# A change to a kernel

A Trainium2 kernel in Tile. Each change is traced through the code before it is run; then its result is given, and at the end why.

## The inputs

From the reference program:

~~~python
D_MODEL = 1024
BATCH = 1
SEQ = 512
DEPTH = 2
GRID_W = 64
N_MEM = 256
HEAD_DIM = 64
NA_HEADS = 6
NA_KH = 8
NA_KW = 16
DIL_PAIRS = ((128, 1), (512, 4), (2048, 16))
DIL_HEADS_PER_GROUP = 2
DIL_HEADS = 6
MEM_HEADS = 4
D_A = 384
D_B = 384
D_B_OUT = 128
D_M = 256
N_BRANCH = 3
D_IN = 3 * D_A + 3 * D_B + D_M + N_BRANCH * D_MODEL
D_FF = 2816
CONV_W = 3
Q_BLOCK = 128
RMS_EPS = 1e-6
NEG_INF = -1e30
kernel_name = 'hybrid_na_dilated_mem_encoder'
_drawn_inputs = setup_inputs
def setup_inputs(seed: int = 0) -> dict:
    key = jax.random.key(seed)
    ks = jax.random.split(key, 20)
    f32 = jnp.float32
    def nrm(k, shape, scale):
        return jax.random.normal(k, shape, f32) * scale
    def gain(k, shape):
        return 1.0 + 0.05 * jax.random.normal(k, shape, f32)
    return {
        'x': nrm(ks[0], (BATCH, SEQ, D_MODEL), 1.0),
        'mem': nrm(ks[1], (BATCH, N_MEM, D_MODEL), 1.0),
        'mem_norm_g': gain(ks[2], (D_MODEL,)),
        'g_pre_mix': gain(ks[3], (DEPTH, D_MODEL)),
        'w_in': nrm(ks[4], (DEPTH, D_MODEL, D_IN), D_MODEL ** -0.5),
        'rpb_na': nrm(ks[5], (DEPTH, NA_HEADS, 2 * NA_KH - 1, 2 * NA_KW - 1), 0.5),
        'w_mem_kv': nrm(ks[6], (DEPTH, D_MODEL, 2 * D_M), D_MODEL ** -0.5),
        'b_gate': nrm(ks[7], (DEPTH, N_BRANCH, D_MODEL), 0.1),
        'w_br_a': nrm(ks[8], (DEPTH, D_A, D_MODEL), D_A ** -0.5),
        'w_br_b': nrm(ks[9], (DEPTH, D_B_OUT, D_MODEL), D_B_OUT ** -0.5),
        'w_br_m': nrm(ks[10], (DEPTH, D_M, D_MODEL), D_M ** -0.5),
        'w_out': nrm(ks[11], (DEPTH, D_MODEL, D_MODEL), D_MODEL ** -0.5),
        'g_post_mix': gain(ks[12], (DEPTH, D_MODEL)),
        'g_pre_ffn': gain(ks[13], (DEPTH, D_MODEL)),
        'w_up': nrm(ks[14], (DEPTH, D_MODEL, 2 * D_FF), D_MODEL ** -0.5),
        'conv_w': nrm(ks[15], (DEPTH, CONV_W, 2 * D_FF), CONV_W ** -0.5),
        'conv_b': nrm(ks[16], (DEPTH, 2 * D_FF), 0.02),
        'w_down': nrm(ks[17], (DEPTH, D_FF, D_MODEL), D_FF ** -0.5),
        'g_post_ffn': gain(ks[18], (DEPTH, D_MODEL)),
    }
def setup_inputs(seed=0):
    import zlib
    import numpy as np
    out = dict(_drawn_inputs(seed))
    spreads = {}
    factors = {}
    for name, (base, spread) in spreads.items():
        noise = np.random.default_rng([zlib.crc32(name.encode()), seed]).standard_normal(out[name].shape)
        drawn = base * np.exp(spread * noise) if base else spread * noise
        out[name] = __import__('jax').numpy.asarray(drawn.astype(out[name].dtype))
    for name, factor in factors.items():
        out[name] = (out[name] * factor).astype(out[name].dtype)
    return out
~~~

## The kernel

This version passes the check below.

~~~python
import heapq
import concourse.bass as bass
import concourse.tile as tile
from concourse import mybir
from concourse._compat import with_exitstack
F32 = mybir.dt.float32
F32R = mybir.dt.float32r
AF = mybir.ActivationFunctionType
ALU = mybir.AluOpType
AX = mybir.AxisListType
D_MODEL = 1024
SEQ = 512
GRID_W = 64
N_MEM = 256
NA_HEADS = 6
MEM_HEADS = 4
D_FF = 2816
KD = D_MODEL // 128
NIN = 44
NFF = D_FF // 128
RMS_EPS = 1e-6
BIG = 1e30
HALVES = (slice(0, 256), slice(256, 512))
FULL = slice(0, 512)
FIRST = (0, 3, 6, 1, 4, 7)
ORDER = mybir.DependencyInfo(mybir.DependencyClass.NoSync, mybir.DependencyReason.DATA)
V_PRE, V_POST, V_PREF, V_POSTF, V_BG, V_CW, V_CB = 0, 8, 16, 24, 32, 56, 188
V_N = 232
LAT_QK, LAT_SM, LAT_T = 1.0, 4.5, 1.5
STEP_A, STEP_B, STEP_M = 9.0, 12.0, 8.0
class Woven:
    def __init__(self, tc):
        self.tc, self.nc = tc, tc.nc
        self.clk, self.seq = 0.0, 0
        self.jobs, self.waiting, self.flags = [], [], set()
        self.prev, self.busy = None, False
    def pe(self, inst, cost):
        ins = inst.ins
        if self.prev is not None:
            self.tc.add_manual_dep(ins, self.prev.name, ORDER, reason="issue order")
        self.prev = ins
        self.clk += cost
    def spawn(self, gen, delay=0.0):
        self.seq += 1
        heapq.heappush(self.jobs, (self.clk + delay, self.seq, gen))
    def _step(self):
        due, _, gen = heapq.heappop(self.jobs)
        self.clk = max(self.clk, due)
        self.busy = True
        got = next(gen, None)
        self.busy = False
        if got is None:
            return
        if isinstance(got, str):
            if got in self.flags:
                self.spawn(gen)
            else:
                self.waiting.append((got, gen))
        else:
            self.spawn(gen, got)
    def tick(self):
        while not self.busy and self.jobs and self.jobs[0][0] <= self.clk:
            self._step()
    def give(self, flag):
        self.flags.add(flag)
        for f, gen in [w for w in self.waiting if w[0] == flag]:
            self.spawn(gen)
        self.waiting = [w for w in self.waiting if w[0] != flag]
    def need(self, *flags):
        for f in flags:
            while f not in self.flags:
                self._step()
@with_exitstack
def tile_hybrid_encoder(ctx, tc, xT, memT, memg, vecs, rpb, w_in, w_kv, w_bra, w_brb, w_brm,
                        w_out, w_up, w_down, c_ident, c_mask, c_tab0, c_tab1, out):
    nc = tc.nc
    depth = w_in.shape[0]
    const = ctx.enter_context(tc.tile_pool(name="const", bufs=1))
    wp = ctx.enter_context(tc.tile_pool(name="wp", bufs=3))
    mp = ctx.enter_context(tc.tile_pool(name="mp", bufs=38))
    hp = ctx.enter_context(tc.tile_pool(name="hp", bufs=16))
    tp = ctx.enter_context(tc.tile_pool(name="tp", bufs=2))
    sp = ctx.enter_context(tc.tile_pool(name="sp", bufs=12))
    ps_mm = ctx.enter_context(tc.tile_pool(name="ps_mm", bufs=3, space=bass.MemoryType.PSUM))
    ps_s = ctx.enter_context(tc.tile_pool(name="ps_s", bufs=2, space=bass.MemoryType.PSUM))
    ps_t = ctx.enter_context(tc.tile_pool(name="ps_t", bufs=2, space=bass.MemoryType.PSUM))
    ps_o = ctx.enter_context(tc.tile_pool(name="ps_o", bufs=1, space=bass.MemoryType.PSUM))
    uid, last_copy = [0], [None]
    wv = Woven(tc)
    def nm(s):
        uid[0] += 1
        return f"{s}_{uid[0]}"
    def big(dt=F32R, shape=(128, 512)):
        return mp.tile(list(shape), dt, tag="m", name=nm("m"))
    def htile(dt=F32R, shape=(128, 512)):
        return hp.tile(list(shape), dt, tag="h", name=nm("h"))
    def ktile(dt=F32R, shape=(128, 512)):
        return tp.tile(list(shape), dt, tag="ka", name=nm("ka"), bufs=6)
    def ytile(shape=(128, 512)):
        return tp.tile(list(shape), F32, tag="y", name=nm("y"), bufs=8)
    def small(tag, bufs, shape=(128, 256)):
        return tp.tile(list(shape), F32, tag=tag, name=nm(tag), bufs=bufs)
    def smalls(n=2):
        return sp.tile([128, n], F32, tag="st", name=nm("st"))
    def mmbank(shape=(128, 512)):
        return ps_mm.tile(list(shape), F32, tag="mm", name=nm("mm"))
    def sbank(shape=(128, 512)):
        return ps_s.tile(list(shape), F32, tag="s", name=nm("s"))
    def tbank(shape=(128, 512)):
        return ps_t.tile(list(shape), F32, tag="pt", name=nm("pt"))
    def obank(p=64):
        return ps_o.tile([p, 512], F32, tag="o", name=nm("o"))
    def f32(ap):
        return ap.bitcast(F32)
    xs = [const.tile([128, 4, 512], F32, name=f"x{i}") for i in range(2)]
    x = [xs[k // 4][:, k % 4, :] for k in range(KD)]
    def load_x(half):
        for i in range(2):
            nc.sync.dma_start(out=xs[i][:, :, half], in_=xT[:, 4 * i:4 * i + 4, half])
    load_x(HALVES[0])
    ident = const.tile([128, 128], F32, name="ident")
    nc.scalar.dma_start(out=ident, in_=c_ident)
    vec = const.tile([128, depth, V_N], F32, name="vec")
    nc.scalar.dma_start(out=vec, in_=vecs)
    mg = const.tile([128, KD], F32, name="mg")
    nc.scalar.dma_start(out=mg, in_=memg)
    mean = const.tile([128, 1], F32, name="mean")
    nc.gpsimd.memset(mean, 1.0 / D_MODEL)
    ones = const.tile([128, 128], F32, name="ones")
    nc.gpsimd.memset(ones, 1.0)
    eps = const.tile([128, 1], F32, name="eps")
    nc.gpsimd.memset(eps, RMS_EPS)
    zero = const.tile([128, 8], F32, name="zero")
    nc.gpsimd.memset(zero, 0.0)
    mask = const.tile([128, 3, 256], F32, name="mask")
    nc.gpsimd.dma_start(out=mask, in_=c_mask)
    tab0 = const.tile([128, 2, 515], F32, name="tab0")
    nc.gpsimd.dma_start(out=tab0, in_=c_tab0)
    tab1 = const.tile([128, 2, 256], F32, name="tab1")
    nc.gpsimd.dma_start(out=tab1, in_=c_tab1)
    def split(src, hi, lo, eng=None):
        last_copy[0] = nc.scalar.copy(hi, src).ins
        (eng or nc.vector).tensor_sub(lo, src, f32(hi))
    def weights(src, K, C, slot=None, eng=None):
        raw = wp.tile([128, K, C], F32, tag="wraw", name=nm("wraw"))
        nc.sync.dma_start(out=raw, in_=src)
        if slot is None:
            hi = wp.tile([128, K, C], F32R, tag="whi", name=nm("whi"), bufs=2)
            lo = wp.tile([128, K, C], F32R, tag="wlo", name=nm("wlo"), bufs=2)
            split(raw, hi, lo, eng)
            return [(hi[:, k, :], lo[:, k, :]) for k in range(K)]
        n = 512 // C
        w = []
        for k in range(0, K, n):
            c = min(n, K - k)
            hi, lo = slot(F32R, (128, c, C)), slot(F32R, (128, c, C))
            split(raw[:, k:k + c, :], hi, lo, eng)
            w += [(hi[:, i, :], lo[:, i, :]) for i in range(c)]
        return w
    def mm(ps, a, b, first, last, cost):
        wv.pe(nc.tensor.matmul(ps, a, b, start=first, stop=last), cost)
    def mm3(ps, a, b, first, last, n=512):
        (ah, al), (bh, bl) = a, b
        cost = max(n, 256) / 2400.0
        mm(ps, ah, bh, first, False, cost)
        mm(ps, ah, bl, False, False, cost)
        mm(ps, al, bh, False, last, cost)
    def transposes(ps, srcs):
        for i, s in enumerate(srcs):
            wv.pe(nc.tensor.transpose(ps[:, 128 * i:128 * i + 128], s, ident), 0.11)
    def linear(ps, w, rhs, cols=FULL, c0=0, k0=0, total=None):
        n = len(w)
        total = total or n
        for k in range(n):
            mm3(ps, [t[:, c0:c0 + 128] for t in w[k]], [t[:, cols] for t in rhs[k0 + k]],
                k0 + k == 0, k0 + k == total - 1, cols.stop - cols.start)
            wv.tick()
    def transpose_split(srcs, slot=big):
        ps = tbank()
        transposes(ps, srcs)
        hi, lo = slot(), slot()
        split(ps, hi, lo)
        return hi, lo
    def sumsq_add(acc, src, first, slot=None):
        if first:
            nc.scalar.activation(acc, src, AF.Square)
        else:
            n = acc.shape[-1]
            sq = slot((128, 256)) if slot else small("sq2", 3) if n == 256 else small("sq", 1, (128, 512))
            nc.scalar.activation(sq, src, AF.Square)
            nc.vector.tensor_add(acc, acc, sq)
    def acctile():
        return small("acc", 2, (128, 512))
    def rstd_job(acc, n, box):
        nb = n // 128
        bank = tbank((128, n + nb))
        pr, pt = bank[:, 0:n], bank[:, n:n + nb]
        for b in range(nb):
            mm(pt[:, b:b + 1], acc[:, 128 * b:128 * b + 128], mean, True, True, 0.11)
        rs = smalls(nb)
        nc.scalar.activation(rs, pt, AF.Sqrt, bias=eps, scale=1.0)
        nc.vector.reciprocal(rs, rs)
        diag = small("h32", 4, (128, n))
        for b in range(nb):
            nc.vector.tensor_scalar_mul(diag[:, 128 * b:128 * b + 128], ident, rs[:, b:b + 1])
        yield 1.2
        mm(pr, ones, diag, True, True, n * 4 / 2400.0)
        box.append(pr)
    def normed(src, g, rs, hi, lo):
        h32 = small("h32", 4)
        nc.vector.scalar_tensor_tensor(out=h32, in0=src, scalar=g, in1=rs, op0=ALU.mult, op1=ALU.mult)
        split(h32, hi, lo)
    def pre_norm_job(l, goff, acc, hs, i):
        half, box = HALVES[i], []
        yield from rstd_job(acc[:, half], 256, box)
        for k in range(KD):
            normed(x[k][:, half], vec[:, l, goff + k:goff + k + 1], box[0], hs[k][0][:, half], hs[k][1][:, half])
        yield 1.2
        wv.give(f"h{l}.{goff}.{i}")
    def post_norm_tile(l, goff, m, ps, og, acc, cols):
        nc.scalar.activation(og[m][:, cols], ps, AF.Copy, scale=vec[:, l, goff + m:goff + m + 1])
        sumsq_add(acc[:, cols], ps, m == 0)
    def end_job(l, goff, og, acc, acc2, i, then):
        half, box = HALVES[i], []
        yield 1.4
        yield from rstd_job(acc[:, half], 256, box)
        for k in range(KD):
            nc.vector.tensor_mul(og[k][:, half], og[k][:, half], box[0])
            nc.vector.tensor_add(x[k][:, half], x[k][:, half], og[k][:, half])
            if acc2 is not None:
                sumsq_add(acc2[:, half], x[k][:, half], k == 0)
            else:
                nc.sync.dma_start(out=out[:, k, half], in_=x[k][:, half])
        if then is not None:
            yield 9.0
            yield from then(i)
    def h_tiles():
        return [(htile(), htile()) for _ in range(KD)]
    def mem_norm_job(l, hm, slot):
        raws = []
        for k2 in range(KD // 2):
            t = slot(F32, (128, 2, N_MEM))
            nc.scalar.dma_start(out=t, in_=memT[:, 2 * k2:2 * k2 + 2, :])
            raws += [t[:, 0, :], t[:, 1, :]]
        acc = small("h32", 4)
        for k in range(KD):
            sumsq_add(acc, raws[k], k == 0)
        yield 14.0
        box = []
        yield from rstd_job(acc, N_MEM, box)
        for k in range(KD):
            t = slot(F32R, (128, 2, N_MEM))
            normed(raws[k], mg[:, k:k + 1], box[0], t[:, 0, :], t[:, 1, :])
            hm.append((t[:, 0, :], t[:, 1, :]))
        yield 1.2
        wv.give(f"mem{l}")
    def mem_v_job(l, ps, vm):
        vT = small("h32", 4)
        nc.scalar.copy(vT, ps)
        yield 0.7
        pt = tbank((128, 2, 128))
        transposes(pt.rearrange("p a b -> p (a b)"), [vT[:, 128 * j:128 * j + 128] for j in range(2)])
        t = big(F32R, (128, 2, 2, 128))
        split(pt, t[:, 0], t[:, 1])
        vm.append(t)
        wv.give(f"vm{l}.{len(vm)}")
    def mem_kv(l, hm, km, vm):
        wv.need(f"mem{l}")
        for m in range(4):
            w = weights(w_kv[l, m], KD, 128)
            ps = mmbank((128, N_MEM))
            linear(ps, w, hm, slice(0, N_MEM))
            if m < 2:
                t = big(F32R, (128, 2, N_MEM))
                split(ps, t[:, 0, :], t[:, 1, :])
                km.append(t)
            else:
                wv.spawn(mem_v_job(l, ps, vm), 0.5)
    def group_weights(srcs, engs):
        return [weights(s, KD, 128, big, e) for s, e in zip(srcs, engs)]
    def group_banks():
        return [mmbank(), mmbank(), sbank(), sbank(), obank(128), tbank()]
    def run_group(grp, hs, half, flag):
        wv.need(flag)
        ws, pss = grp
        for i in range(0, len(ws), 2):
            for k in range(KD):
                rhs = [t[:, half] for t in hs[k]]
                for w, ps in zip(ws[i:i + 2], pss[i:i + 2]):
                    mm3(ps[:, half], w[k], rhs, k == 0, k == KD - 1, 256)
                wv.tick()
    def proj(l, m, hs):
        w = weights(w_in[l, m], KD, 128)
        ps = mmbank()
        linear(ps, w, hs)
        return ps
    def v_job(vT, vs, flag):
        yield 1.0
        vs.append(transpose_split([vT[:, 128 * j:128 * j + 128] for j in range(4)]))
        yield 1.5
        wv.give(flag)
    def softmax_rows(P, S, negmax):
        den = smalls(1)
        nc.scalar.activation(P, S, AF.Exp, bias=negmax, scale=-1.0, accum_out=den)
        nc.vector.reciprocal(den, den)
        nc.vector.tensor_scalar_mul(P, P, den)
    def a_block(ap):
        return ap.rearrange("p (i b c) -> p b i c", i=8, b=4)
    def a_q(ps, qkv):
        hi, lo = big(), big()
        v4 = lambda t: t.rearrange("p (b i c) -> p b i c", b=4, i=8)
        split(a_block(ps), v4(hi), v4(lo))
        qkv[0].append((hi, lo))
    def a_k(ps, qkv):
        kk = [ktile(F32R, (128, 528)) for _ in range(2)]
        for t in kk:
            nc.gpsimd.tensor_copy(t[:, 0:8], zero)
            nc.gpsimd.tensor_copy(t[:, 520:528], zero)
        nc.scalar.activation(kk[0][:, 8:520], ps, AF.Copy, scale=-0.125)
        nc.vector.scalar_tensor_tensor(out=kk[1][:, 8:520], in0=ps, scalar=-0.125, in1=f32(kk[0][:, 8:520]),
                                       op0=ALU.mult, op1=ALU.subtract)
        qkv[1].append(kk)
    def a_v(ps, qkv, flag):
        vT = small("vt", 1, (128, 512))
        ps3 = ps.rearrange("p (r c) -> p r c", r=8)
        vv = vT.rearrange("p (j r c) -> p j r c", j=4, r=8)
        nc.scalar.copy(vv[:, 1:4], ps3[:, :, 8:56].rearrange("p r (j c) -> p j r c", j=3))
        nc.vector.tensor_copy(vv[:, 0, :, 8:16], ps3[:, :, 0:8])
        nc.vector.tensor_copy(vv[:, 0, :, 0:8], ps3[:, :, 56:64])
        wv.spawn(v_job(vT, qkv[2], flag))
    def kwin(t, b):
        ap = t[:, 16 * b:16 * b + 480]
        return bass.AP(ap.tensor, ap.offset, [list(ap.ap[0]), [16, 2], [64, 8], [1, 16]])
    def a_bias(l, h):
        n01, n2r = ytile((128, 2, 256)), ytile((128, 2, 256))
        raw = n2r[:, 1, :]
        nc.gpsimd.dma_start(out=raw, in_=rpb[l, h])
        neg = (n01[:, 0, :], n01[:, 1, :], n01[:, 1, :], n2r[:, 0, :])
        for c, n in ((0, neg[0]), (1, neg[1]), (2, neg[3])):
            nc.gpsimd.tensor_sub(n, mask[:, c, :], raw)
        return neg
    def a_head_job(l, h, qkv, neg, oa):
        qs, ks, vs = qkv
        pr, row = h // 2, 64 * (h % 2)
        qh, ql = (t[row:row + 64, :] for t in qs[pr])
        kh, kl = (t[row:row + 64, :] for t in ks[pr])
        P = []
        for bp in range(2):
            s = sbank((128, 2, 256))
            for b2 in range(2):
                b = 2 * bp + b2
                qsl = slice(128 * b, 128 * b + 128)
                mm3(s[:, b2, :], (qh[:, qsl], ql[:, qsl]), (kwin(kh, b), kwin(kl, b)), True, True, 256)
            S = ytile((128, 2, 256))
            for b2 in range(2):
                b = 2 * bp + b2
                m = smalls(1)
                nc.vector.tensor_tensor_reduce(out=S[:, b2, :], in0=s[:, b2, :], in1=neg[b],
                                               op0=ALU.add, op1=ALU.min, accum_out=m, scale=1.0, scalar=3e38)
                softmax_rows(S[:, b2, :], S[:, b2, :], m)
                P.append(S[:, b2, :])
            yield LAT_QK if bp == 0 else LAT_SM
        vh, vl = vs[pr]
        c0, c1 = slice(0, 128), slice(128, 256)
        t0 = transpose_split([P[0][:, c0], P[3][:, c1], P[0][:, c1], P[1][:, c0]])
        yield 0.6
        t1 = transpose_split([P[1][:, c1], P[2][:, c0], P[2][:, c1], P[3][:, c0]])
        yield LAT_T
        po = obank()
        po2 = po.rearrange("p (b q) -> p b q", b=4)
        order = ((0, t0, 0, po2[:, 0:4:3, :]), (1, t0, 256, po[:, 0:256]),
                 (2, t1, 0, po[:, 128:384]), (3, t1, 256, po[:, 256:512]))
        order = (order[0], order[2], order[1], order[3])
        for j, t, off, dst in order:
            vsl = slice(128 * j + row, 128 * j + row + 64)
            rhs = [u[:, off:off + 256] for u in t]
            if j == 0:
                rhs = [u.rearrange("p (b q) -> p b q", b=2) for u in rhs]
            mm3(dst, (vh[:, vsl], vl[:, vsl]), rhs, j == 0, j == 3, 256)
        if h % 2 == 0:
            oa.append((big(), big()))
        dh, dl = oa[pr]
        src = po2.rearrange("p b (i c) -> p b i c", i=8)
        a, b_ = a_block(dh[row:row + 64, :]), a_block(dl[row:row + 64, :])
        nc.scalar.copy(a, src)
        nc.vector.tensor_sub(b_, src, f32(a))
        yield 1.5
        wv.give(f"oa{l}.{h}")
    def b_cls(ap):
        return ap.rearrange("p (j r) -> p r j", r=4)
    def r3(t):
        return t.rearrange("p (r j) -> p r j", r=4)
    def b_q(ps, qkv):
        hi, lo = big(), big()
        nc.scalar.activation(r3(hi), b_cls(ps), AF.Copy, scale=-0.125)
        nc.vector.scalar_tensor_tensor(out=r3(lo), in0=b_cls(ps), scalar=-0.125, in1=f32(r3(hi)),
                                       op0=ALU.mult, op1=ALU.subtract)
        qkv[0].append((hi, lo))
    def b_k(g, ps, qkv):
        hi, lo = big(), big()
        if g == 0:
            split(ps, hi, lo)
        else:
            split(b_cls(ps), r3(hi), r3(lo))
        qkv[1].append((hi, lo))
    def b_v(g, ps, qkv, flag):
        vT = small("vt", 1, (128, 512))
        if g == 0:
            nc.scalar.copy(vT, ps)
        else:
            nc.scalar.copy(r3(vT), b_cls(ps))
        wv.spawn(v_job(vT, qkv[2], flag))
    def b_job(l, sl, cp, qkv, po, ob):
        qs, ks, vs = qkv
        row = 64 * sl
        P, S1 = [], ytile((128, 2, 256))
        for c2 in range(2):
            r = 2 * cp + c2
            rsl = slice(128 * r, 128 * r + 128)
            S = ytile()
            s0 = sbank()
            mm3(s0, [t[row:row + 64, rsl] for t in qs[0]], [t[row:row + 64, :] for t in ks[0]], True, True)
            m0, m1 = smalls(1), smalls(1)
            nc.vector.tensor_tensor_reduce(out=S, in0=s0, in1=tab0[:, sl, 3 - r:515 - r],
                                           op0=ALU.add, op1=ALU.min, accum_out=m0, scale=1.0, scalar=3e38)
            s1 = sbank((128, 2, 128))
            for g in (1, 2):
                mm3(s1[:, g - 1, :], [t[row:row + 64, rsl] for t in qs[g]], [t[row:row + 64, rsl] for t in ks[g]],
                    True, True, 128)
            nc.vector.tensor_tensor_reduce(out=S1[:, c2, :], in0=s1.rearrange("p a b -> p (a b)"), in1=tab1[:, sl, :],
                                           op0=ALU.add, op1=ALU.min, accum_out=m1, scale=1.0, scalar=3e38)
            nc.vector.tensor_tensor(out=m0, in0=m0, in1=m1, op=ALU.min)
            d0, d1 = smalls(1), smalls(1)
            nc.scalar.activation(S, S, AF.Exp, bias=m0, scale=-1.0, accum_out=d0)
            nc.scalar.activation(S1[:, c2, :], S1[:, c2, :], AF.Exp, bias=m0, scale=-1.0, accum_out=d1)
            nc.vector.tensor_add(d0, d0, d1)
            nc.vector.reciprocal(d0, d0)
            nc.vector.tensor_scalar_mul(S, S, d0)
            nc.vector.tensor_scalar_mul(S1[:, c2, :], S1[:, c2, :], d0)
            P.append([S[:, 128 * i:128 * i + 128] for i in range(4)]
                     + [S1[:, c2, 128 * i:128 * i + 128] for i in range(2)])
            yield LAT_QK if c2 == 0 else LAT_SM
        tt = []
        for i in range(3):
            tt.append(transpose_split([P[c2][2 * i + a] for a in range(2) for c2 in range(2)]))
            yield 0.6 if i < 2 else LAT_T
        for kt in range(4):
            vsl = slice(128 * kt + row, 128 * kt + row + 64)
            off = 256 * (kt % 2)
            mm3(po[:, 256 * cp:256 * cp + 256], [t[:, vsl] for t in vs[0]], [t[:, off:off + 256] for t in tt[kt // 2]],
                kt == 0 and cp == 0, False, 256)
        for g in (1, 2):
            for c2 in range(2):
                r = 2 * cp + c2
                vsl = slice(128 * r + row, 128 * r + row + 64)
                off = 256 * (g - 1) + 128 * c2
                mm3(po[:, 128 * r:128 * r + 128], [t[:, vsl] for t in vs[g]], [t[:, off:off + 128] for t in tt[2]],
                    False, cp == 1 and g == 2 and c2 == 1, 128)
        if cp == 1:
            dh, dl = ob
            src = r3(po)
            a, b_ = b_cls(dh[row:row + 64, :]), b_cls(dl[row:row + 64, :])
            nc.scalar.copy(a, src)
            nc.vector.tensor_sub(b_, src, f32(a))
            yield 1.5
            wv.give(f"ob{l}.{sl}")
    def m_q(ps, qm):
        hi, lo = ktile(), ktile()
        nc.scalar.activation(hi, ps, AF.Copy, scale=-0.125)
        nc.vector.scalar_tensor_tensor(out=lo, in0=ps, scalar=-0.125, in1=f32(hi), op0=ALU.mult, op1=ALU.subtract)
        qm.append((hi, lo))
    def m_head_job(l, h, qm, km, vm, om):
        pr, row = h // 2, 64 * (h % 2)
        kk = [km[pr][row:row + 64, i, :] for i in range(2)]
        P = []
        for qp in range(2):
            s = sbank((128, 2, 256))
            for q2 in range(2):
                qsl = slice(128 * (2 * qp + q2), 128 * (2 * qp + q2) + 128)
                mm3(s[:, q2, :], [t[row:row + 64, qsl] for t in qm[pr]], kk, True, True, 256)
            m = smalls(2)
            nc.vector.tensor_reduce(out=m, in_=s, op=ALU.min, axis=AX.X)
            S = ytile((128, 2, 256))
            for q2 in range(2):
                softmax_rows(S[:, q2, :], s[:, q2, :], m[:, q2:q2 + 1])
                P.append(S[:, q2, :])
            yield LAT_QK if qp == 0 else LAT_SM
        tt = []
        for kt in range(2):
            tt.append(transpose_split([P[q][:, 128 * kt:128 * kt + 128] for q in range(4)]))
            yield 0.6 if kt == 0 else LAT_T
        po = obank()
        for kt in range(2):
            mm3(po, (vm[pr][:, 0, kt, row:row + 64], vm[pr][:, 1, kt, row:row + 64]), tt[kt], kt == 0, kt == 1)
        if h % 2 == 0:
            om.append((big(), big()))
        dh, dl = om[pr]
        split(po, dh[row:row + 64, :], dl[row:row + 64, :])
        yield 1.5
        wv.give(f"om{l}.{h}")
    def attention_job(l, qkva, qkvb, qm, km, vm, oa, ob, om):
        neg = a_bias(l, 0)
        for h in range(NA_HEADS):
            yield f"va{l}.{h // 2}"
            nxt = a_bias(l, h + 1) if h + 1 < NA_HEADS else None
            wv.spawn(a_head_job(l, h, qkva, neg, oa))
            neg = nxt
            yield STEP_A
        for g in range(3):
            yield f"vb{l}.{g}"
        yield f"oa{l}.5"
        ob.append((ktile(), ktile()))
        for sl in range(2):
            po = obank()
            for cp in range(2):
                wv.spawn(b_job(l, sl, cp, qkvb, po, ob[0]))
                yield STEP_B
            yield f"ob{l}.{sl}"
        yield f"qm{l}"
        for h in range(MEM_HEADS):
            wv.spawn(m_head_job(l, h, qm, km, vm, om))
            yield STEP_M
    def gated(l, br, m, hs, wbr, c0, ob, acc):
        psg = proj(l, 20 + 8 * br + m, hs)
        gs = ytile()
        c = V_BG + 8 * br + m
        nc.scalar.activation(gs, psg, AF.Sigmoid, bias=vec[:, l, c:c + 1], scale=1.0)
        psb = mmbank()
        linear(psb, wbr, ob, FULL, c0)
        if br == 0:
            nc.vector.tensor_mul(acc[m], psb, gs)
        else:
            nc.vector.tensor_mul(gs, psb, gs)
            nc.gpsimd.tensor_add(acc[m], acc[m], gs)
    def conv(l, m, ps):
        y = ytile()
        col = lambda o: vec[:, l, o + m:o + m + 1]
        nc.scalar.activation(y, ps, AF.Identity, bias=col(V_CB), scale=col(V_CW + 44))
        nc.vector.scalar_tensor_tensor(out=y[:, 1:512], in0=ps[:, 0:511], scalar=col(V_CW), in1=y[:, 1:512],
                                       op0=ALU.mult, op1=ALU.add)
        nc.vector.scalar_tensor_tensor(out=y[:, 0:511], in0=ps[:, 1:512], scalar=col(V_CW + 88), in1=y[:, 0:511],
                                       op0=ALU.mult, op1=ALU.add)
        return y
    def sublayer_end(l, goff, w_of, rhs, n_half, then):
        og = [ytile() for _ in range(KD)]
        acc = acctile()
        acc2 = acctile() if then is not None else None
        n0 = KD - n_half
        total = len(rhs)
        def one(m, ps, parts, cols):
            k0 = 0
            for w in parts:
                w = w()
                linear(ps, w, rhs, cols, 0, k0, total)
                k0 += len(w)
            post_norm_tile(l, goff, m, ps, og, acc, cols)
        for m in range(n0):
            one(m, mmbank(), w_of(m, None), FULL)
        ws = {m: [p() for p in w_of(m, m - n0)] for m in range(n0, KD)}
        for i, half in enumerate(HALVES):
            for m in (range(n0, KD) if i == 0 else range(KD - 1, n0 - 1, -1)):
                one(m, mmbank()[:, :256], [lambda w=w: w for w in ws[m]], half)
            wv.spawn(end_job(l, goff, og, acc, acc2, i, None if then is None else (lambda i: then(acc2, i))))
    V, G = nc.vector, nc.gpsimd
    acc2 = acctile()
    warm = smalls(1)
    nc.scalar.activation(warm, eps, AF.Sqrt)
    for k in range(KD):
        sumsq_add(acc2[:, HALVES[0]], x[k][:, HALVES[0]], k == 0, ytile)
    hs = h_tiles()
    wv.spawn(pre_norm_job(0, V_PRE, acc2, hs, 0))
    gw = group_weights([w_in[0, m] for m in FIRST[:2]], (V, G))
    load_x(HALVES[1])
    wv.need(f"h0.{V_PRE}.0")
    with tc.issue_after(last_copy[0]):
        for k in range(KD):
            sumsq_add(acc2[:, HALVES[1]], x[k][:, HALVES[1]], k == 0, ytile)
    wv.spawn(pre_norm_job(0, V_PRE, acc2, hs, 1), 4.0)
    gw += group_weights([w_in[0, m] for m in FIRST[2:]], (V, G, V, G))
    hm = []
    wv.spawn(mem_norm_job(0, hm, big), 6.0)
    km, vm = [], []
    for l in range(depth):
        pss = group_banks()
        for i in range(2):
            run_group((gw, pss), hs, HALVES[i], f"h{l}.{V_PRE}.{i}")
        if l == 0:
            mem_kv(l, hm, km, vm)
        qkva, qkvb, qm, oa, ob, om = ([], [], []), ([], [], []), [], [], [], []
        wv.spawn(attention_job(l, qkva, qkvb, qm, km, vm, oa, ob, om))
        for pr in range(3):
            for i, evac in enumerate((a_q, a_k, a_v)):
                ps = pss[3 * pr + i] if pr < 2 else proj(l, 3 * i + pr, hs)
                evac(ps, qkva, *([f"va{l}.{pr}"] if i == 2 else []))
        for g in range(3):
            if g > 0:
                wv.need(f"oa{l}.{2 * g - 1}")
            b_q(proj(l, 9 + g, hs), qkvb)
            b_k(g, proj(l, 12 + g, hs), qkvb)
            b_v(g, proj(l, 15 + g, hs), qkvb, f"vb{l}.{g}")
        wv.need(f"oa{l}.5")
        for i in range(2):
            m_q(proj(l, 18 + i, hs), qm)
        wv.give(f"qm{l}")
        acc = [None] * KD
        for m in range(KD):
            if m == 4:
                wv.need(f"ob{l}.1")
            acc[m] = big(F32)
            gated(l, 0, m, hs, weights(w_bra[l, m], 3, 128, big), 0, oa, acc)
        for m in range(KD):
            if m % 4 == 0:
                wb = weights(w_brb[l, m // 4], 1, 512, big)
            gated(l, 1, m, hs, wb, 128 * (m % 4), ob, acc)
        wv.need(*[f"om{l}.{h}" for h in range(MEM_HEADS)])
        ms = []
        for m in range(KD):
            if m % 2 == 0:
                wb = weights(w_brm[l, m // 2], 2, 256, big)
            gated(l, 2, m, hs, wb, 128 * (m % 2), om, acc)
            hi, lo = big(), big()
            split(acc[m], hi, lo)
            ms.append((hi, lo))
        up = (0, 22, 1, 23, 2, 24)
        hs = h_tiles()
        sublayer_end(l, V_POST, lambda m, i: [lambda: weights(w_out[l, m], KD, 128, big if i is not None and i >= 2 else None)],
                     ms, 6, lambda a, i, l=l, hs=hs: pre_norm_job(l, V_PREF, a, hs, i))
        gw = group_weights([w_up[l, m] for m in up], (G,) * 6)
        pss = group_banks()
        for i in range(2):
            run_group((gw, pss), hs, HALVES[i], f"h{l}.{V_PREF}.{i}")
        fs = []
        for j in range(NFF):
            ys = []
            for half in range(2):
                m = j + NFF * half
                if m in up:
                    ps = pss[up.index(m)]
                else:
                    w = weights(w_up[l, m], KD, 128)
                    ps = mmbank()
                    linear(ps, w, hs)
                ys.append(conv(l, m, ps))
            nc.scalar.activation(ys[0], ys[0], AF.Gelu_apprx_tanh)
            nc.vector.tensor_mul(ys[0], ys[0], ys[1])
            hi, lo = (big(), big()) if j < 19 else (ktile(), ktile())
            split(ys[0], hi, lo)
            fs.append((hi, lo))
        def w_of(m, i):
            return [lambda p0=p0, pn=pn: weights(w_down[l, m, :, p0:p0 + pn, :], pn, 128,
                                                 htile if i is not None and (i == 1 or p0 == 16) else None)
                    for p0, pn in ((0, 8), (8, 8), (16, 6))]
        if l == depth - 1:
            sublayer_end(l, V_POSTF, w_of, fs, 2, None)
            while wv.jobs:
                wv._step()
        else:
            hm, km, vm = [], [], []
            wv.spawn(mem_norm_job(l + 1, hm, htile))
            box = []
            def then(a, i, l=l, box=box):
                if i == 0:
                    box.extend(h_tiles())
                return pre_norm_job(l + 1, V_PRE, a, box, i)
            sublayer_end(l, V_POSTF, w_of, fs, 1, then)
            mem_kv(l + 1, hm, km, vm)
            gw = group_weights([w_in[l + 1, m] for m in FIRST], (G,) * 6)
            wv.need(f"h{l + 1}.{V_PRE}.0")
            hs = box
def _consts():
    import numpy as np
    f32 = np.float32
    ident = np.eye(128, dtype=f32)
    mask = np.empty((3, 128, 256), f32)
    for n, b in enumerate((0, 1, 3)):
        c = 16 * b + np.arange(16)
        kc = 16 * b - 8 + np.arange(32)
        start = np.clip(c - 8, 0, GRID_W - 16)[:, None]
        ok = (kc[None, :] >= start) & (kc[None, :] < start + 16)
        ok = np.broadcast_to(ok.reshape(1, 16, 2, 1, 16), (8, 16, 2, 8, 16)).reshape(128, 256)
        mask[n] = np.where(ok, 0.0, BIG)
    mask = np.ascontiguousarray(mask.transpose(1, 0, 2))
    slopes = (f32(2.0) ** (-f32(8.0) * np.arange(1, 7, dtype=f32) / f32(6.0))).astype(f32)
    j = np.arange(128)
    dj = j[:, None] - j[None, :]
    tab0 = np.empty((128, 2, 515), f32)
    tab1 = np.empty((128, 2, 2, 128), f32)
    for s in range(2):
        d = np.abs(np.arange(515)[None, :] - 3 - 4 * j[:, None])
        tab0[:, s] = np.where(d <= 64, slopes[s] * d.astype(f32), BIG)
        d = np.abs(4 * dj).astype(f32)
        tab1[:, s, 0] = np.where(np.abs(dj) <= 64, slopes[2 + s] * d, BIG)
        tab1[:, s, 1] = np.where(dj % 4 == 0, slopes[4 + s] * d, BIG)
    return {"c_ident": ident, "c_mask": mask,
            "c_tab0": tab0, "c_tab1": tab1.reshape(128, 2, 256)}
def _layout(inputs):
    import numpy as np
    g = {k: np.asarray(v) for k, v in inputs.items()}
    L = g["w_in"].shape[0]
    def tiles(w, c):
        d, n = w.shape[1:]
        return np.ascontiguousarray(w.reshape(L, d // 128, 128, n // c, c).transpose(0, 3, 2, 1, 4))
    def cols(v):
        return v.reshape(L, -1, 128)
    a = {}
    a["xT"] = np.ascontiguousarray(g["x"][0].T.reshape(KD, 128, SEQ).transpose(1, 0, 2))
    a["memT"] = np.ascontiguousarray(g["mem"][0].T.reshape(KD, 128, N_MEM).transpose(1, 0, 2))
    a["memg"] = np.ascontiguousarray(g["mem_norm_g"].reshape(KD, 128).T)
    vec = np.concatenate([cols(g["g_pre_mix"]), cols(g["g_post_mix"]), cols(g["g_pre_ffn"]), cols(g["g_post_ffn"]),
                          cols(g["b_gate"]), cols(g["conv_w"]), cols(g["conv_b"])], axis=1)
    a["vecs"] = np.ascontiguousarray(vec.transpose(2, 0, 1))
    pad = np.zeros((L, NA_HEADS, 15, 31 + 32), g["rpb_na"].dtype)
    pad[..., 16:47] = g["rpb_na"]
    i, cc, t, r, c = np.ogrid[:8, :16, :2, :8, :16]
    a["rpb"] = np.ascontiguousarray(pad[:, :, r - i + 7, 16 * t + c - 8 - cc + 31].reshape(L, NA_HEADS, 128, 256))
    a["w_in"] = tiles(g["w_in"], 128)
    a["w_kv"] = tiles(g["w_mem_kv"], 128)
    a["w_bra"] = tiles(g["w_br_a"], 128)
    a["w_brb"] = tiles(g["w_br_b"], 512)
    a["w_brm"] = tiles(g["w_br_m"], 256)
    a["w_out"] = tiles(g["w_out"], 128)
    a["w_up"] = tiles(g["w_up"], 128)
    a["w_down"] = tiles(g["w_down"], 128)
    a.update(_consts())
    return a
_INS = ["xT", "memT", "memg", "vecs", "rpb", "w_in", "w_kv", "w_bra", "w_brb", "w_brm", "w_out", "w_up", "w_down",
        "c_ident", "c_mask", "c_tab0", "c_tab1"]
def kernel(**inputs):
    import numpy as _np
    import concourse.bacc as _bacc
    import concourse.tile as _tile
    from concourse import mybir as _mybir
    from concourse.bass_utils import run_bass_kernel_spmd as _run
    nc = _bacc.Bacc("TRN2", target_bir_lowering=False, num_devices=1)
    laid = _layout(inputs)
    arrays, args = {}, []
    for name in _INS:
        a = laid[name]
        arrays[f"in_{name}_dram"] = a
        args.append(nc.dram_tensor(f"in_{name}_dram", a.shape, _mybir.dt.from_np(a.dtype), kind="ExternalInput").ap())
    args.append(nc.dram_tensor("out_0_dram", (128, KD, SEQ), F32, kind="ExternalOutput").ap())
    with _tile.TileContext(nc) as tc:
        tile_hybrid_encoder(tc, *args)
    r = _run(nc, [arrays], core_ids=[0])
    got = r.results[0]["out_0_dram"]
    return _np.ascontiguousarray(got.transpose(1, 0, 2).reshape(D_MODEL, SEQ).T)[None]
~~~

## The check

Each version is built for the chip and then run in the instruction-level simulator with its race detector on. The run must end, and the outputs must be finite and agree with the reference within bounds. A version can fail by a data race, a semaphore race, a deadlock, NaN or inf, wrong values, a read of memory that it has not written, or a refusal by the build. The simulator fills memory that was never written with NaN and refuses most reads of bytes that still belong to an earlier tile. Tile gives a tile its slot at its first write; tiles of one tag take their slots in the order in which the code first writes them, while other ready work may be reordered; a deadlock over slots is found when the kernel is built.

## Change 1, to the kernel above

~~~diff
--- before.py
+++ after.py
@@ -85,7 +85,7 @@
     ps_s = ctx.enter_context(tc.tile_pool(name="ps_s", bufs=2, space=bass.MemoryType.PSUM))
     ps_t = ctx.enter_context(tc.tile_pool(name="ps_t", bufs=2, space=bass.MemoryType.PSUM))
     ps_o = ctx.enter_context(tc.tile_pool(name="ps_o", bufs=1, space=bass.MemoryType.PSUM))
-    uid, last_copy = [0], [None]
+    uid, last_copy, last_act = [0], [None], [None]
     wv = Woven(tc)
     def nm(s):
         uid[0] += 1
@@ -186,7 +186,7 @@
             nc.scalar.activation(acc, src, AF.Square)
         else:
             n = acc.shape[-1]
-            sq = slot((128, 256)) if slot else small("sq2", 3) if n == 256 else small("sq", 1, (128, 512))
+            sq = slot((128, 256)) if slot else small("sq2", 4) if n == 256 else small("sq", 1, (128, 512))
             nc.scalar.activation(sq, src, AF.Square)
             nc.vector.tensor_add(acc, acc, sq)
     def acctile():
@@ -321,7 +321,7 @@
                                        op0=ALU.mult, op1=ALU.subtract)
         qkv[1].append(kk)
     def a_v(ps, qkv, flag):
-        vT = small("vt", 1, (128, 512))
+        vT = small("sq", 1, (128, 512))
         ps3 = ps.rearrange("p (r c) -> p r c", r=8)
         vv = vT.rearrange("p (j r c) -> p j r c", j=4, r=8)
         nc.scalar.copy(vv[:, 1:4], ps3[:, :, 8:56].rearrange("p r (j c) -> p j r c", j=3))
@@ -404,7 +404,7 @@
             split(b_cls(ps), r3(hi), r3(lo))
         qkv[1].append((hi, lo))
     def b_v(g, ps, qkv, flag):
-        vT = small("vt", 1, (128, 512))
+        vT = small("sq", 1, (128, 512))
         if g == 0:
             nc.scalar.copy(vT, ps)
         else:
@@ -524,7 +524,7 @@
         psg = proj(l, 20 + 8 * br + m, hs)
         gs = ytile()
         c = V_BG + 8 * br + m
-        nc.scalar.activation(gs, psg, AF.Sigmoid, bias=vec[:, l, c:c + 1], scale=1.0)
+        last_act[0] = nc.scalar.activation(gs, psg, AF.Sigmoid, bias=vec[:, l, c:c + 1], scale=1.0).ins
         psb = mmbank()
         linear(psb, wbr, ob, FULL, c0)
         if br == 0:
@@ -542,6 +542,8 @@
                                        op0=ALU.mult, op1=ALU.add)
         return y
     def sublayer_end(l, goff, w_of, rhs, n_half, then):
+        with tc.issue_after(last_act[0]):
+            nc.scalar.activation(smalls(1), eps, AF.Sqrt)
         og = [ytile() for _ in range(KD)]
         acc = acctile()
         acc2 = acctile() if then is not None else None
@@ -623,8 +625,8 @@
             ms.append((hi, lo))
         up = (0, 22, 1, 23, 2, 24)
         hs = h_tiles()
-        sublayer_end(l, V_POST, lambda m, i: [lambda: weights(w_out[l, m], KD, 128, big if i is not None and i >= 2 else None)],
-                     ms, 6, lambda a, i, l=l, hs=hs: pre_norm_job(l, V_PREF, a, hs, i))
+        sublayer_end(l, V_POST, lambda m, i: [lambda: weights(w_out[l, m], KD, 128, (None, None, ktile, big)[min(i, 3)])],
+                     ms, 8, lambda a, i, l=l, hs=hs: pre_norm_job(l, V_PREF, a, hs, i))
         gw = group_weights([w_up[l, m] for m in up], (G,) * 6)
         pss = group_banks()
         for i in range(2):
@@ -641,7 +643,7 @@
                     ps = mmbank()
                     linear(ps, w, hs)
                 ys.append(conv(l, m, ps))
-            nc.scalar.activation(ys[0], ys[0], AF.Gelu_apprx_tanh)
+            last_act[0] = nc.scalar.activation(ys[0], ys[0], AF.Gelu_apprx_tanh).ins
             nc.vector.tensor_mul(ys[0], ys[0], ys[1])
             hi, lo = (big(), big()) if j < 19 else (ktile(), ktile())
             split(ys[0], hi, lo)
~~~

### Trace

1. The hunks, in order.
 - `uid, last_copy, last_act` adds a one-entry holder.
 - `sumsq_add`: tag "sq2" goes from 3 to 4 buffers of 1,024 B per partition.
 - `a_v` and `b_v`: `vT` moves from tag "vt" to tag "sq" (1 buffer, 2,048 B).
 - `gated`: the Sigmoid instruction is kept in `last_act`.
 - `sublayer_end`: a Sqrt of `eps` into a `smalls(1)` tile is placed after `last_act[0]`.
 - The `w_out` call: slots are `(None, None, ktile, big)[min(i, 3)]`, and `n_half` goes from 6 to 8.
 - The feed-forward loop: the Gelu instruction is kept in `last_act`.

2. "sq2" and "vt". One more "sq2" buffer costs 1,024 B and the loss of "vt" frees 2,048 B, so the pool shrinks by 1,024 B per partition. No space question follows.

3. `vT` in tag "sq". Can the single slot lock up? `vT` is written in `a_v`, and read by the transposes of a later `v_job`. The next `vT` waits for those transposes. The other user of "sq" is `sumsq_add` with n = 512, which after the change occurs only for FULL columns in the down sublayer, after all of the layer's `v_job` runs: `attention_job` yields on `va` and `vb` flags that `v_job` gives. Between two `a_v` calls of one layer no "sq" tile of the other kind is traced. Shapes match at [128, 512] F32. The order is acyclic.

4. The early Sqrt. `last_act[0]` holds a Sigmoid before the first `sublayer_end` (24 `gated` calls precede it) and a Gelu before the second, so it is never None there. The output tile [128, 1] and the input `eps` are both F32 in SBUF, on ScalarE, which is legal. `eps` is written by `nc.gpsimd.memset(eps, RMS_EPS)`. The "st" tile has no reader, so its slot frees after this write. Closed.

5. The `w_out` slots. With KD = 8 and `n_half` = 8, `n0 = KD - n_half` = 0. The loop `for m in range(n0)` makes no trip, so `w_of(m, None)` is never called and `min(i, 3)` never meets None. `ws` is built with i = m: m = 0 and 1 take the two whi/wlo slots, m = 2 takes `ktile`, and m = 3 to 7 take `big`.
 Each slotted weight has K = 8, C = 128, n = 4: two chunks of hi and lo, thus 4 tiles of 2,048 B. For `ktile` that is 4 of 6 slots; the earlier holders are `ob` (2) and `qm` (4), whose last readers are the br 1 matmuls and the memory heads, both traced earlier. The size fits, as the tag already holds 528-wide tiles.
 For `big`, 5 × 4 = 20 tiles beside the 16 of `ms` gives 36 of 38 slots. The other holders (`acc`, `oa`, `om`, branch weights, `km`, `vm` among them) have only earlier readers. The following `group_weights` asks for 24 more, which wait on matmuls traced before it. No cycle appears.

6. whi/wlo: m = 0 and m = 1 hold both buffers until their last use in half 1. Nothing inside `sublayer_end` asks for a third. The next `weights` with no slot is in the feed-forward loop, later. Closed by `bufs=2`.

7. Now the half loops at n0 = 0: `for m in (range(n0, KD) if i == 0 else range(KD - 1, n0 - 1, -1))`. Half 0 runs m = 0, 1, ..., 7. Half 1 runs m = 7, 6, ..., 0. Each trip calls `post_norm_tile`, which ends in `sumsq_add(acc[:, cols], ps, m == 0)`.
 - Half 0, m = 0: `first` is true, and `nc.scalar.activation(acc, src, AF.Square)` writes acc[:, 0:256]. m = 4 and m = 7 add to those columns. Correct.
 - Half 1, m = 7, the first trip: `first` is false. `sq` is written, and then `nc.vector.tensor_add(acc, acc, sq)` reads acc[:, 256:512].
 Who wrote acc[:, 256:512] before? In the base code n0 was 2, and the m = 0 trip ran with `FULL`, so its Square initialised all 512 columns. That trip no longer exists. Half 0 touches only columns 0 to 255. `acc = acctile()` contains no write of its own.

8. Could another line fill it? `acc2` is a separate tile of tag "acc". `end_job` for half 0 reads acc[:, 0:256] and writes only `acc2`. `tc.issue_after` adds order, not data. So nothing writes acc[:, 256:512] before the m = 7 trip. The tag has two buffers: the bytes are either never-written NaN or those of the earlier `acc2` of the first pre-norm. Either is an illegal read.

9. Does the scheduler perhaps move the m = 0 Square ahead? That trip writes bytes which seven earlier trips read and write, and dependency tracking keeps the traced order, so m = 0 comes last. Half 1, m = 0 then overwrites the accumulated sum with the square of tile 0 alone. Even with the bad read let through, the mean square for half 1 would rest on 128 of 1,024 rows, so `rstd_job` would scale columns 256 to 511 wrongly.

10. The down sublayer. n_half is 1 in layer 0 and 2 in the last layer, so n0 is 7 or 6. Its m = 0 trip still runs FULL and initialises `acc` whole. That call is unaffected. As for `acc2`, `end_job` walks k = 0 to 7 upwards in each half, so its first write comes first.

11. Weighing. The slot, space and order questions of steps 2 to 6 close without a build fault. The certain fault is in layer 0's attention output: the VectorE add for half 1, m = 7 reads 256 columns of `acc` that this tile never wrote. It happens on every schedule and precedes the wrong norm of step 9. NaN on the way is the nearest alternative label, since never-written bytes hold NaN, but the cause met first is the unwritten read. The forecast is a failure by reading unwritten memory.

Verdict before the run: it reads memory that it has not written, or goes out of bounds (chance of passing: 2 in 100).

### Result

The version read memory that it had not written, or went out of bounds.

~~~text
RuntimeError: Attempt to read data for sbuf tensor acc_793_3715 (id: 647) accessed memory that's uninitialized
~~~

## Trying a fix

Steps 7 and 8 found this fault: `acc_793_3715` is the sublayer's `acc`, whose columns 256 to 511 the m = 7 trip adds to before any write. Step 9's late overwrite at m = 0 shares the cause. The repair is to make each range's first visited tile write its sum.

~~~diff
--- before.py
+++ after.py
@@ -218,7 +218,7 @@
         yield 1.2
         wv.give(f"h{l}.{goff}.{i}")
-    def post_norm_tile(l, goff, m, ps, og, acc, cols):
+    def post_norm_tile(l, goff, m, ps, og, acc, cols, first):
         nc.scalar.activation(og[m][:, cols], ps, AF.Copy, scale=vec[:, l, goff + m:goff + m + 1])
-        sumsq_add(acc[:, cols], ps, m == 0)
+        sumsq_add(acc[:, cols], ps, first)
     def end_job(l, goff, og, acc, acc2, i, then):
         half, box = HALVES[i], []
@@ -550,5 +550,5 @@
         n0 = KD - n_half
         total = len(rhs)
-        def one(m, ps, parts, cols):
+        def one(m, ps, parts, cols, first):
             k0 = 0
             for w in parts:
@@ -556,11 +556,12 @@
                 linear(ps, w, rhs, cols, 0, k0, total)
                 k0 += len(w)
-            post_norm_tile(l, goff, m, ps, og, acc, cols)
+            post_norm_tile(l, goff, m, ps, og, acc, cols, first)
         for m in range(n0):
-            one(m, mmbank(), w_of(m, None), FULL)
+            one(m, mmbank(), w_of(m, None), FULL, m == 0)
         ws = {m: [p() for p in w_of(m, m - n0)] for m in range(n0, KD)}
         for i, half in enumerate(HALVES):
             for m in (range(n0, KD) if i == 0 else range(KD - 1, n0 - 1, -1)):
-                one(m, mmbank()[:, :256], [lambda w=w: w for w in ws[m]], half)
+                one(m, mmbank()[:, :256], [lambda w=w: w for w in ws[m]], half,
+                    n0 == 0 and m == i * (KD - 1))
             wv.spawn(end_job(l, goff, og, acc, acc2, i, None if then is None else (lambda i: then(acc2, i))))
     V, G = nc.vector, nc.gpsimd
~~~

With `n0` = 0 the Square initialises columns 0 to 255 at m = 0 and columns 256 to 511 at m = 7; seven adds follow in each range. The down sublayer keeps its FULL Square at m = 0. No tile is added: "m" peaks at 36 of 38 for `w_out` and `ms`, "ka" at 4 of 6. A hidden slot lock-up from `n_half` = 8 or the shared "sq" tag remains possible, but traced readers precede each reuse, so a pass is expected. Chance of passing: 88 in 100.

The patched version passed the check.

The pass confirms the read and its cure: each column range now starts with a Square, and no extra order, overlap or part of the change is given up. The separate hunks were not tested alone, and the patched version was not run on a chip. The forecast's "traced readers precede each reuse" is false for "sq": `a_v` for `pr` 1 writes its `vT` before the transposes of `pr` 0 are traced. No other place needs mending.

## Why change 1 failed

The deciding rule, read only what was written, is the check's own; the trip order comes from the code. The same `m == 0` test stands in the kernel before the change, where n0 was 2 and the m = 0 trip ran FULL.

A chip would be harmed too (not run): by the code, the late m = 0 Square overwrites the sum, leaving 128 of 1,024 rows in that norm.

The trace in hindsight. Step 7 decided it, by running half 1 from m = 7 with `first` false; step 8 ruled out another writer. Step 7 holds, and so does the conclusion of step 8.

Step 8's "writes only `acc2`" is loose, since `end_job` also writes `og` and `x`, but nothing it writes lies in `acc`. "Uninitialized" fits step 8's never-written alternative, though the message does not say which slot the tile held.

The second fault, step 9's overwrite by a late m = 0 Square, is absent from the patched version, where m = 0 in half 1 adds. Its pass also bears out in the simulator that the slot, space and order questions of steps 2 to 6 bring no fault.

To carry over. When a parameter change empties a loop that also initialised an accumulator, follow the remaining trips in order, reversed loops included, and check that each column range is initialised before its first add and that no later trip overwrites the sum.
